# A change to a kernel

A Trainium2 kernel in raw Bass. Each change is traced through the code before it is run; then its result is given, and at the end why.

## The inputs

From the reference program:

~~~python
D_MODEL = 1024
BATCH = 1
SEQ = 512
DEPTH = 2
DEC_BATCH = 8
DEC_SEQ = 8
PAST_LEN = 4096
PAGE_SIZE = 128
N_EVEN = (DEPTH + 1) // 2
N_ODD = DEPTH // 2
HALF = D_MODEL // 2
MLSTM_HEADS = 4
MLSTM_HD = HALF // MLSTM_HEADS
RWKV_HD = 64
RWKV_HEADS = HALF // RWKV_HD
RWKV_W_LORA = 64
RWKV_A_LORA = 64
RWKV_G_LORA = 128
GLA_HEADS = 4
GLA_DK = HALF // 2 // GLA_HEADS
GLA_DV = HALF // GLA_HEADS
GLA_QK = GLA_HEADS * GLA_DK
GLA_GATE_RANK = 16
GLA_TAU = 16.0
S5_CH = HALF
S5_GROUP = 16
S5_GROUPS = S5_CH // S5_GROUP
S5_P = 64
D_FF = ((8 * D_MODEL // 3 + 255) // 256) * 256
CONV_W = 3
CHUNK = 64
EPS = 1e-6
RWKV_LN_EPS = 64e-5
M_INIT = -1e30
MLSTM_COLS = 4 * HALF + 2 * MLSTM_HEADS
RWKV_COLS = 3 * HALF + RWKV_W_LORA + RWKV_A_LORA + RWKV_G_LORA
EVEN_COLS = MLSTM_COLS + RWKV_COLS
GLA_COLS = 2 * GLA_QK + 2 * HALF + GLA_GATE_RANK
ODD_COLS = GLA_COLS + S5_CH
kernel_name = 'hybrid_mlstm_rwkv7_gla_s5_step'
~~~

The reference program's inputs, by name, type and shape:

~~~text
x_prompt: float32 [1, 512, 1024]
x_sample: float32 [8, 8, 1024]
state_mlstm_C: float32 [1, 8, 4, 128, 128]
state_mlstm_n: float32 [1, 8, 4, 128]
state_mlstm_m: float32 [1, 8, 4]
state_rwkv_S: float32 [1, 8, 8, 64, 64]
state_rwkv_shift: float32 [1, 8, 1792]
state_gla_S: float32 [1, 8, 4, 64, 128]
state_s5_re: float32 [1, 8, 32, 64]
state_s5_im: float32 [1, 8, 32, 64]
state_ffn_conv: float32 [2, 8, 2, 5632]
norm_mix: float32 [2, 1024]
norm_ffn: float32 [2, 1024]
norm_final: float32 [1024]
e_w_in: float32 [1, 1024, 3848]
e_b_if: float32 [1, 8]
e_mu: float32 [1, 1792]
e_w0: float32 [1, 512]
e_w_up: float32 [1, 64, 512]
e_a0: float32 [1, 512]
e_a_up: float32 [1, 64, 512]
e_g_up: float32 [1, 128, 512]
e_k_k: float32 [1, 512]
e_k_a: float32 [1, 512]
e_r_k: float32 [1, 512]
e_ln_m_g: float32 [1, 512]
e_ln_r_g: float32 [1, 512]
e_ln_r_b: float32 [1, 512]
e_w_out: float32 [1, 1024, 1024]
o_w_in: float32 [1, 1024, 2064]
o_a_up: float32 [1, 16, 256]
o_a_b: float32 [1, 256]
o_ln_g: float32 [1, 512]
o_lam_re: float32 [1, 32, 64]
o_lam_im: float32 [1, 32, 64]
o_log_step: float32 [1, 32]
o_b_re: float32 [1, 32, 64, 16]
o_b_im: float32 [1, 32, 64, 16]
o_c_re: float32 [1, 32, 16, 64]
o_c_im: float32 [1, 32, 16, 64]
o_d: float32 [1, 512]
o_w_glu: float32 [1, 512, 512]
o_w_out: float32 [1, 1024, 1024]
f_w_up: float32 [2, 1024, 5632]
f_conv_w: float32 [2, 3, 5632]
f_conv_b: float32 [2, 5632]
f_w_down: float32 [2, 2816, 1024]
~~~

## The kernel

This version passes the check below. Parts that the changes do not touch are left out, as marked.

~~~python
from contextlib import ExitStack
import numpy as np
import concourse.bass as bass
from concourse import mybir
from concourse.alu_op_type import AluOpType as ALU
F32 = mybir.dt.float32
ACT = mybir.ActivationFunctionType
AX = mybir.AxisListType
P = 128
D_MODEL, SEQ, DEC_BATCH, DEC_SEQ = 1024, 512, 8, 8
HALF = D_MODEL // 2
NSAMP = DEC_BATCH * DEC_SEQ
T = SEQ + NSAMP
TH = T // 2
KT = D_MODEL // P
D_FF = ((8 * D_MODEL // 3 + 255) // 256) * 256
FT = D_FF // P
# ... lines 18 to 21 left out
L = 128
LR = 64
NCH = SEQ // L
NCR = SEQ // LR
SG, SC, SP = 32, 16, 64
BL = 8
NB = T // BL
NBP = SEQ // BL
GRANK, GLA_TAU = 16, 16.0
# ... lines 31 to 37 left out
E_TILES = 30
O_TILES = 16
ADDS = ("e_out", "down0", "o_out", "down1")
# ... lines 41 to 46 stand in the diff
                  ("o_in", O_TILES), ("o_out", 8), ("ffn1", 2 * FT), ("down1", 8)):
    USE[_name] = _u
# ... lines 49 to 51 left out
for _name, _n in (("norm_mix", 16), ("norm_ffn", 16), ("norm_final", 8), ("mu", 14), ("w0", 4), ("a0", 4),
                  ("k_k", 4), ("k_a", 4), ("r_k", 4), ("ln_m_g", 4), ("ln_r_g", 4), ("ln_r_b", 4),
                  ("a_b", 2), ("o_ln_g", 4), ("o_d", 4), ("sgn", 1), ("b_if", 1)):
# ... lines 55 to 61 left out
for _name, _n in (("ident", 128), ("ones", 128), ("headones", 128), ("scan128", T), ("scan64", T),
                  ("mneg", 128), ("mneg_s", 64), ("gla", GLEV * 128), ("gla_s", 4 * 64),
                  ("rk", 5 * 64), ("rk_s", 5 * 64), ("seq", 8), ("idpair", 64), ("sel", 4 * 128)):
# ... lines 65 to 79 left out
    s, tt = i[:, None], i[None]
# ... lines 81 to 99 left out
class Chain:
    def __init__(self, eng, sem):
        self.eng, self.sem, self.n, self.i, self.per = eng, sem, 0, None, 0
    def __call__(self, ins):
        ins.then_inc(self.sem, 1)
        self.n += 1
        if self.i is None:
# ... lines 107 to 116 stand in the diff
    ctx = ExitStack()
# ... lines 118 to 123 stand in the diff
            def __init__(self):
                self.made = {}
            def __call__(self, name):
                if name not in self.made:
                    self.made[name] = sem(name)
# ... lines 129 to 137 stand in the diff
        ext = sb("ext", P, 2, 2 + SEQ + 10 * DEC_BATCH)
# ... lines 139 to 154 stand in the diff
            return v.rearrange(f"p ({' '.join(names)}) -> p {' '.join(names)}", **dict(zip(names[1:], shape[1:])))
# ... lines 156 to 161 left out
        ident, ones, headones = c_("ident", 128), c_("ones", 128), c_("headones", 128)
        sel = c_("sel", 512, 4).rearrange("p (h n) -> p h n", h=4)
        seqmask = c_("seq", 8)
        def tt(eng, out, a, b, op):
            return eng.tensor_tensor(out, a, b, op)
        def stt(out, a, s, b, op0, op1):
            return nc.vector.scalar_tensor_tensor(out=out, in0=a, scalar=s, in1=b, op0=op0, op1=op1)
        def bc(v, axis, n):
            v = v.unsqueeze(axis)
            shape = list(v.shape)
            shape[axis] = n
# ... lines 173 to 178 stand in the diff
        lora = at(W0, 2, 512)
        wif = at(W0 + 1024, KT, 36)
# ... lines 181 to 185 left out
        W2 = W1 + 8 * T
# ... lines 187 to 201 left out
        wlm = at(W4 + 128, 4, 8)
# ... lines 203 to 209 stand in the diff
        rkp = at(W1, 4, T)
# ... lines 211 to 214 left out
        PF = at(X0 + 1536, 2, 4, 64)
# ... lines 216 to 222 left out
        UVm = dring[:, 0:4096].rearrange("p (a q j n) -> p a q j n", a=2, q=4, j=8)
        actv = at(0, FT, T)
# ... lines 225 to 234 stand in the diff
        def all_free(eng, name, n):
            for s in range(2):
                eng.wait_ge(FREE[s], (USE[name] + n) // 2 + 1)
# ... lines 238 to 240 left out
        wad = at(10048, KT, GRANK)
# ... lines 242 to 263 left out
        ZZ = at(21504, 2, SG, NB)
# ... lines 265 to 268 left out
        gt = at(24064, SG, SC)
# ... lines 270 to 276 stand in the diff
        x0st = dring[:, 0:256].rearrange("p (g j) -> p g j", g=SG)
        x0sw = dring[:, 4352:4608].rearrange("p (g j) -> p g j", g=SG)
        SO = dring[:, 4608:4896].rearrange("p (g j) -> p g j", g=SG)
        st1 = dring[:, 4896:5152].rearrange("p (g j) -> p g j", g=SG)
        st2 = dring[:, 5152:5408].rearrange("p (g j) -> p g j", g=SG)
        tab = sqf[:, 0:768].rearrange("p (k g) -> p k g", g=SG)
        cur = sqf[:, 768:960].rearrange("p (a k g) -> p a k g", a=2, k=3)
# ... lines 284 to 292 left out
        def odd_sp(sp, stream, out):
# ... lines 294 to 297 left out
            sp.wait_ge(S("proj_done"), USE["o_in"] + O_TILES)
# ... lines 299 to 302 left out
            sp.dma_start(o["sG"], SSg).then_inc(S("sG_written"), 16)
            sp.wait_ge(S("ycat"), 12)
# ... lines 305 to 311 stand in the diff
                         up.rearrange("p a s b -> p a (s b)")).then_inc(S("u_scratched"), 16)
# ... lines 313 to 318 left out
            sp.wait_ge(S("s5_kc"), 8)
# ... lines 320 to 325 stand in the diff
            yv = y_scr.rearrange("(g c) t b -> t c g b", c=SC)
            for t in range(BL):
                sp.dma_start(yv[t], Yb[SC * t:SC * t + SC]).then_inc(S("y_scratched"), 16)
# ... lines 329 to 345 stand in the diff
            pool.wait_ge(S("s5_lam"), 1)
            neg = v_("sgn")
            chain(G.tensor_scalar(Gy[:, :, 0, :], BC4[:, 2], neg, -1.0, ALU.mult, ALU.mult))
            chain(G.tensor_scalar(gsw[:, 0], BC4[:, 3], neg, None, ALU.mult))
            for k in range(BL):
                g, sw, nsw = Gy[:, :, k, :], gsw[:, k % 2], gsw[:, (k + 1) % 2]
                r, i = bc(lr, 2, SC), bc(lis, 2, SC)
                chain(tt(G, Gy[:, :, k + 1, :], g, r, ALU.mult))
                chain(tt(G, gt, sw, i, ALU.mult))
                chain(tt(G, Gy[:, :, k + 1, :], Gy[:, :, k + 1, :], gt, ALU.subtract))
                chain(tt(G, nsw, sw, r, ALU.mult))
                chain(tt(G, gt, g, i, ALU.mult))
                tt(G, nsw, nsw, gt, ALU.add).then_inc(S("s5_g"), 1)
# ... lines 359 to 372 stand in the diff
                    last = mm(PP[2 + t][:, a, 0:TH], aup[:, t * P:(t + 1) * P], adown[:, a * TH:(a + 1) * TH])
# ... lines 374 to 377 left out
            for c in range(NCH + 1):
                n, c0 = (L, L * c) if c < NCH else (NSAMP, SEQ)
# ... lines 380 to 453 left out
            for b in range(8):
                if b >= 2:
                    pe.wait_ge(S("s5_zc"), b - 1)
                for e in range(4):
# ... lines 458 to 464 stand in the diff
                for e in range(4):
# ... lines 466 to 471 left out
            pe.wait_ge(S("glu_in"), 16)
            for m in range(4):
                for a in range(2):
                    for k in range(4):
# ... lines 476 to 485 stand in the diff
            evac("o_in", 2, 6, ACT.Copy, zo[:, 2:8, :])
            evac("o_in", 8, 4, ACT.Silu, zo[:, 8:12, :])
# ... lines 488 to 504 left out
            for c in range(NCH + 1):
                n, c0 = (L, L * c) if c < NCH else (NSAMP, SEQ)
# ... lines 507 to 516 left out
                act.sem_inc(S("hn_src"), 1)
# ... lines 518 to 524 stand in the diff
            A(t_c, t_c, ACT.Sin).then_inc(S("s5_trig"), 1)
            for b in range(8):
                act.wait_ge(S("s5_ft"), b + 1)
                A(FZT[:, 4 * b:4 * b + 4, :].rearrange("p a b -> p (a b)"), bank(b % 2), ACT.Copy).then_inc(
# ... lines 529 to 534 left out
            for b in range(8):
                act.wait_ge(S("s5_z"), b + 1)
                A(ZZ[:, 0, 4 * b:4 * b + 4, :].rearrange("p a b -> p (a b)"), bank(4 + b % 2)[:, 0:4 * NB],
                  ACT.Copy).then_inc(S("s5_zc"), 1)
            for b in range(8):
                act.wait_ge(S("s5_y"), b + 1)
                A(Yb[:, 4 * b:4 * b + 4, :].rearrange("p a b -> p (a b)"), bank(6 + b % 2)[:, 0:4 * NB],
                  ACT.Copy).then_inc(S("s5_yc"), 1)
# ... lines 543 to 545 left out
# ... lines 546 to 553 stand in the diff
                la, b_ = LA[:, t, :], BC[:, t, :]
                chain(stt(la, la, 0.0, b_, ALU.min, ALU.subtract))
# ... lines 556 to 626 left out
            for t in range(2):
# ... lines 628 to 630 left out
                tt(V, s4, s4, PP[t][:, :, :], ALU.add).then_inc(S("gs_st"), 1)
            head_norm("gn", zo[:, 0:4, :], LAX, GDV, mean=False)
            dve.wait_ge(S("sG_written"), 16)
            for h in range(4):
                stt(hT[:, h, :], zo[:, h, :], v_("o_ln_g", h), zo[:, 8 + h, :], ALU.mult,
                    ALU.mult).then_inc(S("ycat"), 1)
            dve.wait_ge(S("ycat"), 12)
# ... lines 638 to 644 stand in the diff
# ... lines 645 to 651 left out
                if shift:
# ... lines 653 to 659 stand in the diff
# ... lines 660 to 710 left out
            with dve.Fori(0, NBP // 2) as i:
                chain.loop(i, 8)
                for e in range(2):
                    z = ZZ[:, :, :, bass.ds(2 * i + e, 1)].rearrange("p k g a -> p k (g a)")
# ... lines 715 to 727 stand in the diff
# ... lines 728 to 731 left out
# ... lines 732 to 750 stand in the diff
                sp.dma_start(o[name], src).then_inc(S("out_written"), 16)
            sp.dma_start(cst[:], d["consts"]).then_inc(S("consts_in"), 16)
# ... lines 753 to 755 left out
            sp.dma_start(wif, d["w_if"]).then_inc(S("e_small_in"), 16)
# ... lines 757 to 773 left out
            sp.dma_start(o["sC"], Csf).then_inc(S("sC_written"), 16)
# ... lines 775 to 778 left out
            sp.wait_ge(S("rs_st"), 1)
# ... lines 780 to 786 stand in the diff
            if do_odd:
                odd_sp(sp, stream, out)
# ... lines 789 to 814 stand in the diff
                for k in range(KT):
                    pe.wait_ge(S("sq_ready"), 8 * n + k + 1)
# ... lines 817 to 844 stand in the diff
# ... lines 845 to 853 left out
            def mlstm():
# ... lines 855 to 870 left out
                for c in range(NCH + 1):
                    n, c0 = (L, L * c) if c < NCH else (NSAMP, SEQ)
# ... lines 873 to 928 left out
            def rwkv():
# ... lines 930 to 1088 left out
                for p in range(RP):
                    pe.wait_ge(S("rw_bonusc"), p + 1)
                    for a in range(2):
                        last = mm(PP[p][:, a, 0:TH], lora[:, 1, p * P:(p + 1) * P], zr[:, 13, a * TH:(a + 1) * TH])
# ... lines 1093 to 1118 stand in the diff
        def _(act):
            A = nc.scalar.activation
            chain = Chain(act, S("act_chain"))
            def norm(n):
                for k in range(KT):
                    if n == 0:
                        act.wait_ge(S("x_in"), 16 * KT)
                    else:
                        act.wait_ge(FREE[k % 2], USE[ADDS[n - 1]] // 2 + k // 2 + 2)
                    if 8 * n + k >= 2:
                        act.wait_ge(S("sq_used"), 8 * n + k - 1)
# ... lines 1130 to 1135 stand in the diff
                        act.wait_ge(S("proj_done"), 2 * i + (USE[name] + j0 + s + 1))
                        out = dst[:, bass.ds(2 * i + s, 1), :].rearrange("p a n -> p (a n)")
                        A(halves(out), pair(s), func, scale=scale).then_inc(FREE[s], 1)
            def to_ext(s, lead):
                e = ext[:, s, :]
                A(e[:, lead:lead + TH], PP[s][:, 0, 0:TH], ACT.Copy)
                A(e[:, lead + TH:lead + SEQ], PP[s][:, 1, 0:SEQ - TH], ACT.Copy)
                samp = e[:, lead + SEQ:lead + SEQ + (8 + lead) * 8].rearrange("p (j n) -> p j n", j=8)
                return A(samp[:, :, lead:lead + 8],
                         PP[s][:, 1, SEQ - TH:TH].rearrange("p (j n) -> p j n", j=8), ACT.Copy)
            def head_norm(nm, src, sqs, n, eps, mean=True):
                for h in range(4):
                    act.wait_ge(S("hn_xc" if mean else "hn_src"), HN[nm] + h + 1)
                    A(sqs[:, h, :], src[:, h, :], ACT.Square).then_inc(S("hn_sq"), 1)
                for h in range(4):
                    act.wait_ge(S("hn_var"), HN[nm] + h + 1)
# ... lines 1152 to 1165 stand in the diff
            chain(A(halves(r_f), PP[2][32:36, :, 0:TH], ACT.Identity, bias=v_("b_if", rows=4, r0=32)))
# ... lines 1167 to 1182 left out
            for c in range(NCH + 1):
                n, c0 = (L, L * c) if c < NCH else (NSAMP, SEQ)
# ... lines 1185 to 1231 left out
            for c in range(NCR + 1):
                if c >= 2:
                    act.wait_ge(S("rk_s"), c - 1)
                for q in range(2):
                    act.wait_ge(S("rk_tok"), 2 * c + q + 1)
                    A(tok[:, c % 2, 2 * q:2 * q + 2, :, :].rearrange("p a b c -> p (a b c)"), bank(4)[:, 0:384],
                      ACT.Copy).then_inc(S("rk_tokc"), 1)
# ... lines 1239 to 1242 left out
            r1_copy(NCR)
# ... lines 1244 to 1254 stand in the diff
        def _(dve):
            V = nc.vector
            chain = Chain(dve, S("dve_chain"))
            def norm(n, vname, k0, out=None):
                dve.wait_ge(S("rms_sqrt"), n + 1)
                chain(V.reciprocal(rstd[:, :], rstd[:, :]))
# ... lines 1261 to 1266 stand in the diff
                        dve.wait_ge(S("proj_done"), 2 * i + (USE[name] + s + 1))
                        x = xT[:, bass.ds(2 * i + s, 1), :].rearrange("p a n -> p (a n)")
                        tt(V, halves(x), pair(s), halves(x), ALU.add).then_inc(FREE[s], 1)
            def head_norm(nm, src, sqs, n, mean=True):
# ... lines 1271 to 1275 left out
                for h in range(4):
# ... lines 1277 to 1288 stand in the diff
                        samp = e[:, 2 + SEQ:2 + SEQ + 80].rearrange("p (j n) -> p j n", j=8)
                        par = convp[:, l, :].rearrange("p (t s k) -> p t s k", s=2, k=4)[
                            :, bass.ds(i, 1), s, :].rearrange("p a k -> p (a k)")
                        cin = convin.rearrange("p (t s) k -> p t s k", s=2)[:, bass.ds(i, 1), s, :].rearrange(
                            "p a k -> p (a k)").rearrange("p (j n) -> p j n", j=8)
                        cout = convout.rearrange("p (t s) k -> p t s k", s=2)[:, bass.ds(i, 1), s, :].rearrange(
                            "p a k -> p (a k)")
                        chain(V.tensor_copy(samp[:, :, 0:2], cin))
                        c = cv[:, s, :]
                        cs = c[:, SEQ:T].rearrange("p (j n) -> p j n", j=8)
                        V.tensor_scalar(c[:, 0:SEQ], e[:, 0:SEQ], par[:, 0:1], par[:, 3:4], ALU.mult, ALU.add)
                        chain(V.tensor_scalar(cs, samp[:, :, 0:8], par[:, 0:1], par[:, 3:4], ALU.mult, ALU.add))
                        for k in (1, 2):
                            stt(c[:, 0:SEQ], e[:, k:k + SEQ], par[:, k:k + 1], c[:, 0:SEQ], ALU.mult, ALU.add)
                            ins = stt(cs, samp[:, :, k:k + 8], par[:, k:k + 1], cs, ALU.mult, ALU.add)
                            if k == 1 or s == 0:
                                chain(ins)
                            else:
                                ins.then_inc(S("gate_conv"), 1)
                        V.tensor_copy(cout[:, 0:2], e[:, SEQ:SEQ + 2])
                        V.tensor_copy(cout[:, 2:18].rearrange("p (j n) -> p j n", j=8),
                                      samp[:, :, 8:10]).then_inc(S(f"ext_free{s}"), 1)
# ... lines 1311 to 1317 stand in the diff
                chain(V.tensor_tensor_scan(r_B, c_("scan128", T, 4), r_f, 0.0, ALU.mult, ALU.add))
                dve.wait_ge(S("e_small_in"), 80)
# ... lines 1320 to 1375 left out
            def mlstm():
# ... lines 1377 to 1386 left out
                for c in range(NCH + 1):
                    n, c0 = (L, L * c) if c < NCH else (NSAMP, SEQ)
# ... lines 1389 to 1475 left out
            def rwkv():
# ... lines 1477 to 1485 left out
                def level(c, k):
                    top = 5 if c < NCR else 2
                    for q in range(2):
# ... lines 1489 to 1494 left out
                        else:
                            dst = new[:, :, 1, :] if k < top else PF[:, c % 2, 2 * q:2 * q + 2, :]
# ... lines 1497 to 1537 left out
                for p in range(RP):
                    dve.wait_ge(S("rw_gate"), p + 1)
                    tt(V, halves(hT[:, 4 + p, :]), halves(yr[:, p, :]), pair(p), ALU.mult).then_inc(S("ycat"), 1)
            sq_tmp = sq
            for s in range(2):
                dve.sem_inc(FREE[s], 1)
            dve.wait_ge(S("vec_in"), 16)
# ... lines 1545 to 1562 stand in the diff
def _tiles(w):
# ... lines 1564 to 1569 left out
def host_arrays(x_prompt, x_sample, state_mlstm_C, state_mlstm_n, state_mlstm_m, state_rwkv_S, state_rwkv_shift,
# ... lines 1571 to 1585 left out
    wif = np.zeros((D_MODEL, 36), np.float32)
    wif[:, 0:4], wif[:, 32:36] = w[:, m4:m4 + 4], w[:, m4 + 4:m4 + 8]
    d["w_if"] = wif.reshape(KT, P, 36).transpose(1, 0, 2)
    d["w_down"] = np.concatenate([_tiles(a) for a in f_w_down])
# ... lines 1590 to 1661 left out
    return tuple(np.ascontiguousarray(a) for a in out)
~~~

## The check

Each version is built for the chip and then run in the instruction-level simulator with its race detector on. The run must end, and the outputs must be finite and agree with the reference within bounds. A version can fail by a data race, a semaphore race, a deadlock, NaN or inf, wrong values, a read of memory that it has not written, or a refusal by the build. The simulator fills memory that was never written with NaN and refuses most reads of bytes that still belong to an earlier tile.

## Change 1, to the kernel above

~~~diff
--- before.py
+++ after.py
@@ -41,6 +41,17 @@
 RUNS = {"e_in": (0, E_TILES), "e_out": (30, 8), "ffn0": (38, 2 * FT),
         "o_in": (38 + 2 * FT, O_TILES), "o_out": (54 + 2 * FT, 8), "ffn1": (62 + 2 * FT, 2 * FT)}
 W_TILES = 62 + 4 * FT
+DCH = ((0, 8), (8, 7), (15, 7))
+CHUNK0 = {}
+_u = 0
+for _name, _n in (("e_in", E_TILES), ("e_out", 8), ("ffn0", 2 * FT), ("down0", 24),
+                  ("o_in", O_TILES), ("o_out", 8), ("ffn1", 2 * FT), ("down1", 24)):
+    CHUNK0[_name] = _u
+    _u += _n
+SPLIT = {"e_in": 0, "e_out": 1, "ffn0": 2, "o_in": 3, "o_out": 4, "ffn1": 5}
+NEXT = {"e_in": "e_out", "e_out": "ffn0", "ffn0": "down0", "down0": "o_in", "o_in": "o_out", "o_out": "ffn1",
+        "ffn1": "down1", "down1": None}
+AHEAD = FT - KT
 USE = {}
 _u = 0
 for _name, _n in (("e_in", E_TILES), ("e_out", 8), ("ffn0", 2 * FT), ("down0", 8),
@@ -107,10 +118,12 @@
             self.eng.wait_ge(self.sem, self.n)
         else:
             self.eng.wait_ge(self.sem, self.i * self.per + self.n)
-    def loop(self, i, per):
+    def loop(self, i, per, first=0):
         self.i, self.per, self.start = i, per, self.n
+        self.n -= per * first
+        self.first = first
     def end_loop(self, times):
-        assert self.n - self.start == self.per, (self.n - self.start, self.per)
+        assert self.n + self.per * self.first - self.start == self.per, (self.n - self.start, self.per)
         self.n = self.start + self.per * times
         self.i = None
 def program(nc, d, o, stages):
@@ -118,6 +131,10 @@
     with ctx:
         def sb(name, *shape):
             return ctx.enter_context(nc.sbuf_tensor(name, list(shape), F32))
+        def both(name, *shape):
+            with nc.sbuf_tensor(name + "_r", list(shape), mybir.dt.float32r) as rounded:
+                pass
+            return sb(name, *shape), rounded
         def sem(name):
             return ctx.enter_context(nc.semaphore(name))
         class Sems:
@@ -129,9 +146,9 @@
                 return self.made[name]
         S = Sems()
         xT = sb("xT", P, KT, T)
-        hT = sb("hT", P, KT, T)
+        hT, hT_r = both("hT", P, KT, T)
         w_ring = sb("w_ring", P, 2, KT * P)
-        down_ring = sb("down_ring", P, 2, FT * P)
+        dual, dual_r = both("dual", P, 5632)
         cst = sb("cst", P, NCONST)
         vec = sb("vec", P, NVEC)
         convp = sb("convp", P, 2, CONVC)
@@ -139,16 +156,21 @@
         rstd = sb("rstd", P, T)
         sq = sb("sq", P, 2, T)
         NA = 28600
+        R0, R1_ = (0, 12672), (15896, 12672)
+        with nc.sbuf_tensor("arena_r0", [P, R0[1]], mybir.dt.float32r) as arena_r0:
+            with nc.sbuf_tensor("gap", [P, R1_[0] - R0[1]], F32):
+                with nc.sbuf_tensor("arena_r1", [P, R1_[1]], mybir.dt.float32r) as arena_r1:
+                    pass
         arena = sb("arena", P, NA)
         PP = [ctx.enter_context(nc.psum_tensor(f"PP{i}", [P, 2, 512], F32)) for i in range(4)]
         def bank(b, n=512):
             return PP[b // 2][:, b % 2, 0:n]
         def pair(i):
             return PP[i][:, :, 0:TH]
-        def at(off, *shape):
+        def at(off, *shape, mem=None):
             n = int(np.prod(shape))
             assert off + n <= NA, (off, n)
-            v = arena[:, off:off + n]
+            v = (arena if mem is None else mem)[:, off:off + n]
             if len(shape) == 1:
                 return v
             names = [f"a{i}" for i in range(len(shape))]
@@ -173,6 +195,10 @@
             return v.to_broadcast(shape)
         def mm(out, lhsT, rhs, start=True, stop=True):
             return nc.tensor.matmul(out, lhsT, rhs, start=start, stop=stop)
+        def mm3(out, w, w_low, x, x_low, start, stop):
+            mm(out, w, x, start, False)
+            mm(out, w, x_low, False, False)
+            return mm(out, w_low, x, False, stop)
         zm = at(0, 16, T)
         zr = at(9216, 14, T)
         W0 = 9216 + 14 * T
@@ -203,7 +229,26 @@
         r_mp, r_rl, r_dec, r_m0, r_mo = (rsm[0:4, k, :] for k in range(5))
         Cs = hT[:, :, :].rearrange("p a b -> p (a b)")[:, 0:4128].rearrange("p (h j n) -> p h j n", h=4, j=8)
         Csf = hT[:, :, :].rearrange("p a b -> p (a b)")[:, 0:4128].rearrange("p (g n) -> p g n", n=129)
-        dring = down_ring[:, :, :].rearrange("p a b -> p (a b)")
+        dring = dual[:, :]
+        class Rounded:
+            def __init__(self, f, r):
+                self.f, self.r = f, r
+        def on(where, off, *shape):
+            n = int(np.prod(shape))
+            if where == DUAL:
+                return Rounded(at(off, *shape, mem=dual), at(off, *shape, mem=dual_r))
+            r, base = (arena_r0, 0) if off < R1_[0] else (arena_r1, R1_[0])
+            assert off - base + n <= R1_[1]
+            return Rounded(at(off, *shape), at(off - base, *shape, mem=r))
+        DUAL, ARENA = 0, 1
+        w_hi, w_lo = (on(DUAL, o, 2, KT * P) for o in (0, 2 * KT * P))
+        wif_hi = on(DUAL, 5248, KT, 36)
+        wif_lo = on(ARENA, W2 + 6 * T, KT, 36)
+        wad_hi, wad_lo = (on(DUAL, 5248 + KT * GRANK * k, KT, GRANK) for k in range(2))
+        H_HI = {"e_in": [on(ARENA, W2 + T * k, T) for k in range(6)] + [on(DUAL, 4096 + T * k, T)
+                                                                      for k in range(2)]}
+        for name_, off in (("e_out", 4608), ("ffn0", 15896), ("o_in", 22848), ("o_out", 4608), ("ffn1", 15896)):
+            H_HI[name_] = [on(ARENA, off + T * k, T) for k in range(KT)]
         Km = dring[0:64, 0:4096].rearrange("p (h j n) -> p h j n", h=4, j=8)
         AR = at(0, 4, 2, T)
         BK = at(4608, 4, 2, T)
@@ -225,10 +270,11 @@
         cv = at(12672, 3, T)
         convin = at(14400, 2 * FT, 16)
         convout = at(15104, 2 * FT, 18)
+        act_lo = on(ARENA, 0, FT, T)
+        act_hi = on(ARENA, 15896, FT, T)
         block = ctx.enter_context(nc.Block())
         do_odd = stages > 1
         WL = [S("w_landed0"), S("w_landed1")]
-        DL = [S("down_landed0"), S("down_landed1")]
         FREE = [S("psum_free0"), S("psum_free1")]
         runs = ["e_in", "e_out", "ffn0"] + (["o_in", "o_out", "ffn1"] if do_odd else [])
         last_tile = RUNS[runs[-1]][0] + RUNS[runs[-1]][1]
@@ -270,7 +316,7 @@
         XX = at(26112, SG, NB + 1)
         BC4 = at(26112, 4, SG, SC)
         up = dring[:, 0:4 * T].rearrange("p (a s b) -> p a s b", a=4, s=BL)
-        wglu = dring[:, 2304:4352].rearrange("p (k n) -> p k n", k=4)
+        wglu = at(9216, 4, HALF)
         LAX = at(14784, 4, T)
         Yf_tok = at(0, 4, T)
         sgl = at(2304, 4, T)
@@ -305,7 +351,6 @@
             sp.wait_ge(S("out_written"), 16 * 6)
             sp.dma_start(tab[:, 0:3, :], d["s5_lam"]).then_inc(S("s5_in"), 16)
             sp.dma_start(BC4, d["s5_bc"]).then_inc(S("s5_in"), 16)
-            sp.dma_start(wglu, d["w_glu"]).then_inc(S("glu_in"), 16)
             sp.dma_start(x0sw, d["s5_x0"][:, 1]).then_inc(S("x0_in"), 16)
             sp.wait_ge(S("s5_up"), 1)
             sp.dma_start(u_scr.rearrange("(a p) s b -> p a (s b)", p=P),
@@ -320,6 +365,7 @@
             for s in range(BL):
                 sp.dma_start(Mt[SC * s:SC * s + SC, :, SC * s:P], Kb[:, :, 0:P - SC * s]).then_inc(S("M_in"), 16)
             sp.wait_ge(S("s5_zc"), 8)
+            sp.dma_start(wglu, d["w_glu"]).then_inc(S("glu_in"), 16)
             for r in range(2):
                 sp.dma_start(ZZ[64 * r:64 * r + 64, 1], ZZ[64 - 64 * r:128 - 64 * r, 0]).then_inc(S("zsw_in"), 16)
             sp.wait_ge(S("s5_yc"), 8)
@@ -329,17 +375,20 @@
             sp.wait_ge(S("y_scratched"), 16 * BL)
             sp.dma_start(Yf.rearrange("p a s b -> p a (s b)"),
                          y_scr.rearrange("(a p) s b -> p a (s b)", p=P)).then_inc(S("Y_in"), 16)
-            sp.wait_ge(S("s5_so"), 1)
+            sp.wait_ge(S("s5_scan"), 1)
             out("s5", SO)
             stream("o_out")
+            sp.wait_ge(S("proj_done"), USE["ffn1"])
+            sp.wait_ge(S("out_written"), 16 * 7)
+            sp.dma_start(convin, d["conv_state"][1]).then_inc(S("convin_in"), 16)
             stream("ffn1")
+            stream("down1")
             for s in range(2):
                 sp.wait_ge(S(f"ext_free{s}"), 1 + 7 + 2 * FT)
             out("conv1", convout)
             sp.wait_ge(S("h_ready"), 40)
             out("y", hT[:])
-        def odd_pool(pool):
-            chain = Chain(pool, S("pool_chain"))
+        def odd_pool(pool, chain):
             G = nc.gpsimd
             pool.wait_ge(S("ycat"), 12)
             G.memset(Mt.rearrange("p a b -> p (a b)"), 0.0).then_inc(S("s5_mzero"), 1)
@@ -359,14 +408,15 @@
                 pool.wait_ge(S("s5_g"), k + 1)
         def odd_pe(pe, norm, project, head_norm):
             norm(2)
-            pe.wait_ge(S("h_ready"), 24)
-            pe.wait_ge(S("o_small_in"), 32)
+            pe.wait_ge(S("h_lo"), 32)
+            pe.wait_ge(S("small_split"), 2)
             for a in range(2):
+                h = slice(a * TH, (a + 1) * TH)
                 for k in range(KT):
-                    last = mm(PP[2][0:GRANK, a, 0:TH], wad[:, k, :], hT[:, k, a * TH:(a + 1) * TH], k == 0,
-                              k == KT - 1)
+                    last = mm3(PP[2][0:GRANK, a, 0:TH], wad_hi.r[:, k, :], wad_lo.r[:, k, :],
+                               H_HI["o_in"][k].r[:, h], hT_r[:, k, h], k == 0, k == KT - 1)
             last.then_inc(S("ad_done"), 1)
-            project("o_in", hT)
+            project("o_in")
             pe.wait_ge(S("ad_copied"), 1)
             for t in range(2):
                 for a in range(2):
@@ -458,7 +508,7 @@
                     last = mm(bank(4 + b % 2)[:, e * NB:(e + 1) * NB], FZT[:, 4 * b + e, :], Ub[:, 4 * b + e, :])
                 last.then_inc(S("s5_z"), 1)
             pe.wait_ge(S("M_in"), 16 * BL)
-            pe.wait_ge(S("s5_scan"), 1)
+            pe.wait_ge(S("s5_scan"), 2)
             for b in range(8):
                 if b >= 2:
                     pe.wait_ge(S("s5_yc"), b - 1)
@@ -476,10 +526,10 @@
                         last = mm(PP[m][:, a, 0:TH], wglu[:, k, m * P:(m + 1) * P], Yf_tok[:, k, a * TH:(a + 1) * TH],
                                   k == 0, k == 3)
                 last.then_inc(S("s5_glu"), 1)
-            pe.wait_ge(S("ycat"), 16)
-            project("o_out", hT)
-        def odd_act(act, A, chain, norm, evac, head_norm):
+            project("o_out")
+        def odd_act(act, A, chain, norm, evac, head_norm, split_h):
             norm(2)
+            split_h("o_in")
             act.wait_ge(S("ad_done"), 1)
             A(halves(adown), PP[2][0:GRANK, :, 0:TH], ACT.Copy).then_inc(S("ad_copied"), 1)
             evac("o_in", 0, 2, ACT.Copy, zo[:, 0:2, :], GDK ** -0.5)
@@ -518,7 +568,7 @@
             head_norm("gn", zo[:, 0:4, :], LAX, GDV, EPS, mean=False)
             act.wait_ge(S("ycat"), 12)
             act.wait_ge(S("s5_in"), 32)
-            A(t_s, l_st, ACT.Exp).then_inc(S("s5_step"), 1)
+            A(t_s, l_st, ACT.Exp).then_inc(S("s5_trig"), 1)
             act.wait_ge(S("s5_ab"), 1)
             A(t_er, t_a, ACT.Exp)
             A(t_s, t_s, ACT.Sin)
@@ -546,8 +596,10 @@
             for m in range(4):
                 act.wait_ge(S("s5_glu"), m + 1)
                 A(halves(sgl[:, m, :]), pair(m), ACT.Sigmoid).then_inc(S("s5_sig"), 1)
-        def odd_dve(dve, V, chain, norm, residual, head_norm):
+            split_h("o_out")
+        def odd_dve(dve, V, chain, norm, residual, head_norm, split_h):
             norm(2, "norm_mix", 8)
+            split_h("o_in")
             dve.wait_ge(S("out_written"), 16 * 5)
             for t in range(2):
                 dve.wait_ge(S("gl_sp"), t + 1)
@@ -638,7 +690,7 @@
             for k in range(4):
                 last = V.tensor_copy(up[:, k], zo[:, 12 + k, :].rearrange("p (b s) -> p s b", s=BL))
             last.then_inc(S("s5_up"), 1)
-            dve.wait_ge(S("s5_step"), 1)
+            dve.wait_ge(S("s5_trig"), 1)
             chain(tt(V, t_a, l_re, t_s, ALU.mult))
             chain(tt(V, t_b, l_im, t_s, ALU.mult))
             for out, shift in ((t_s, 0.0), (t_c, np.pi / 2)):
@@ -653,7 +705,7 @@
                     ins.then_inc(S("s5_ab"), 1)
                 else:
                     chain(ins)
-            dve.wait_ge(S("s5_trig"), 1)
+            dve.wait_ge(S("s5_trig"), 2)
             chain(tt(V, lr, t_er, t_c, ALU.mult))
             chain(tt(V, li, t_er, t_s, ALU.mult))
             V.tensor_scalar(lis, li, v_("sgn"), None, ALU.mult).then_inc(S("s5_lam"), 1)
@@ -715,13 +767,13 @@
                     dst = XX[:, :, bass.ds(2 * i + e + 1, 1)].rearrange("p g a -> p (g a)")
                     step(cur[:, e], cur[:, 1 - e], z, dst)
                 chain.end_loop(NBP // 2)
-            V.tensor_copy(SO[:, :, 0], cur[:, 0, 0, :]).then_inc(S("s5_end"), 1)
+            V.tensor_copy(SO[:, :, 0], cur[:, 0, 0, :])
             dve.wait_ge(S("x0_in"), 32)
             x0 = x0st
             tt(V, st1, x0, bc(lr8, 2, 8), ALU.mult)
             chain(tt(V, st2, x0sw, bc(lis8, 2, 8), ALU.mult))
             chain(tt(V, st1, st1, st2, ALU.add))
-            tt(V, SO[:, :, 1:9], st1, ZZ[:, 0, :, NBP:NB], ALU.add).then_inc(S("s5_so"), 1)
+            tt(V, SO[:, :, 1:9], st1, ZZ[:, 0, :, NBP:NB], ALU.add).then_inc(S("s5_scan"), 1)
             V.tensor_copy(XX[:, :, NBP:NB], x0).then_inc(S("s5_scan"), 1)
             dve.wait_ge(S("Y_in"), 16)
             dve.wait_ge(S("s5_y"), 8)
@@ -732,19 +784,50 @@
             for m in range(4):
                 dve.wait_ge(S("s5_sig"), m + 1)
                 tt(V, hT[:, 4 + m, :], Yf_tok[:, m, :], sgl[:, m, :], ALU.mult).then_inc(S("ycat"), 1)
+            split_h("o_out")
             residual("o_out")
         @block.sync
         def _(sp):
             def stream(name):
-                t0, n = RUNS[name]
-                n = min(n, last_tile - t0 - 2)
-                if n <= 0:
+                c0 = CHUNK0[name]
+                if name in RUNS:
+                    t0, n = RUNS[name]
+                    with sp.Fori(0, (n - 2) // 2) as i:
+                        for s in range(2):
+                            sp.wait_ge(S("w_split"), 2 * i + (c0 + s + 1))
+                            sp.dma_start(w_ring[:, s, :], d["w"][bass.ds(2 * i + (t0 + 2 + s), 1)].rearrange(
+                                "a p n -> p (a n)")).then_inc(WL[s], 16)
+                    done = c0 + n
+                else:
+                    l = int(name[4:])
+                    def load(e, i):
+                        tile, j = e // 3, e % 3
+                        k0, nk = DCH[j]
+                        if i is None:
+                            sp.wait_ge(S("w_split"), c0 + e - 1)
+                            src = d["w_down"][8 * l + tile, :, k0 * P:(k0 + nk) * P]
+                        else:
+                            sp.wait_ge(S("w_split"), 6 * i + (c0 + e - 1))
+                            src = d["w_down"][bass.ds(2 * i + (8 * l + tile), 1), :, k0 * P:(k0 + nk) * P].rearrange(
+                                "a p n -> p (a n)")
+                        sp.dma_start(w_ring[:, e % 2, 0:nk * P], src).then_inc(WL[e % 2], 16)
+                    with sp.Fori(0, 3) as i:
+                        for e in range(2, 8):
+                            load(e, i)
+                    for e in range(20, 24):
+                        load(e, None)
+                    done = c0 + 24
+                nxt = NEXT[name]
+                if nxt is None:
                     return
-                with sp.Fori(0, n // 2) as i:
-                    for s in range(2):
-                        sp.wait_ge(S("proj_done"), 2 * i + (USE[name] + s + 1))
-                        sp.dma_start(w_ring[:, s, :], d["w"][bass.ds(2 * i + (t0 + 2 + s), 1)].rearrange(
-                            "a p n -> p (a n)")).then_inc(WL[s], 16)
+                for s in range(2):
+                    sp.wait_ge(S("w_split"), done + s - 1)
+                    if nxt in RUNS:
+                        sp.dma_start(w_ring[:, s, :], d["w"][RUNS[nxt][0] + s]).then_inc(WL[s], 16)
+                    else:
+                        k0, nk = DCH[s]
+                        sp.dma_start(w_ring[:, s, 0:nk * P], d["w_down"][8 * int(nxt[4:]), :, k0 * P:(k0 + nk) * P]
+                                     ).then_inc(WL[s], 16)
             nout = [0]
             def out(name, src):
                 nout[0] += 16
@@ -780,7 +863,10 @@
             sp.dma_start(o["sS"], SS).then_inc(S("sS_written"), 16)
             stream("e_out")
             sp.wait_ge(S("sS_written"), 16)
+            sp.wait_ge(S("proj_done"), USE["ffn0"])
+            sp.dma_start(convin, d["conv_state"][0]).then_inc(S("convin_in"), 16)
             stream("ffn0")
+            stream("down0")
             for s in range(2):
                 sp.wait_ge(S(f"ext_free{s}"), 1 + 7 + FT)
             out("conv0", convout)
@@ -789,26 +875,62 @@
             if not do_odd:
                 all_free(sp, "down0", 8)
                 out("y", xT[:])
-            sp.wait_ge(S("sC_written"), 16)
+            for n in ("sC_written", "sS_written", "sG_written"):
+                sp.wait_ge(S(n), 16)
             sp.wait_ge(S("out_written"), nout[0])
         @block.gpsimd
         def _(pool):
+            G = nc.gpsimd
+            chain = Chain(pool, S("pool_chain"))
+            def split(w, hi, lo, sem):
+                one = ones[:, 0:w.shape[1]] if len(w.shape) == 3 else ones[:, 0:1]
+                one = bc(ones[:, 0:1], 1, w.shape[1]) if len(w.shape) == 3 else one
+                chain(tt(G, hi.r, w, one.to_broadcast(list(w.shape)), ALU.mult))
+                tt(G, lo.r, w, hi.r, ALU.subtract).then_inc(sem, 1)
+            def chunk(s, n=KT * P):
+                hi, lo = (Rounded(v.f[:, s, 0:n], v.r[:, s, 0:n]) for v in (w_hi, w_lo))
+                split(w_ring[:, s, 0:n], hi, lo, S("w_split"))
+            def project(name, first=0):
+                with pool.Fori(first, RUNS[name][1] // 2) as i:
+                    chain.loop(i, 2, first)
+                    for s in range(2):
+                        pool.wait_ge(WL[s], 16 * i + 16 * (CHUNK0[name] // 2 + 1))
+                        pool.wait_ge(S("proj_done"), 2 * i + (USE[name] + s - 1))
+                        chunk(s)
+                    chain.end_loop(RUNS[name][1] // 2 - first)
             def down(l):
-                pool.wait_ge(S("proj_done"), USE["e_out" if l == 0 else "o_out"] + 8)
-                if l == 1:
-                    pool.wait_ge(S("out_written"), 16 * 7)
-                pool.dma_start(convin, d["conv_state"][l]).then_inc(S("convin_in"), 16)
-                for s in range(2):
-                    pool.dma_start(down_ring[:, s, :], d["w_down"][8 * l + s]).then_inc(DL[s], 16)
-                with pool.Fori(0, 3) as i:
-                    for s in range(2):
-                        pool.wait_ge(S("proj_done"), 2 * i + (USE[f"down{l}"] + s + 1))
-                        pool.dma_start(down_ring[:, s, :], d["w_down"][bass.ds(2 * i + (8 * l + 2 + s), 1)].rearrange(
-                            "a p n -> p (a n)")).then_inc(DL[s], 16)
+                pool.wait_ge(S("proj_done"), USE[f"down{l}"] - 1)
+                with pool.Fori(0, 4) as i:
+                    chain.loop(i, 6)
+                    for e in range(6):
+                        tile, j = e // 3, e % 3
+                        pool.wait_ge(WL[e % 2], 48 * i + 16 * (CHUNK0[f"down{l}"] // 2 + e // 2 + 1))
+                        if j == 1:
+                            pool.wait_ge(S("proj_done"), 2 * i + (USE[f"down{l}"] + tile))
+                        else:
+                            pool.wait_ge(S("chunk_used"), 4 * i + (16 * l + 2 * tile + (j == 2)))
+                        chunk(e % 2, DCH[j][1] * P)
+                    chain.end_loop(4)
+            pool.wait_ge(S("consts_in"), 16)
+            pool.wait_ge(S("e_small_in"), 16 * 5)
+            split(wif, wif_hi, wif_lo, S("small_split"))
+            for s in range(2):
+                pool.wait_ge(WL[s], 16)
+                chunk(s)
+            project("e_in", 1)
+            pool.wait_ge(S("rs_st"), 1)
+            project("e_out")
+            project("ffn0")
             down(0)
-            if do_odd:
-                odd_pool(pool)
-                down(1)
+            pool.wait_ge(S("chunk_used"), 16)
+            pool.wait_ge(S("o_small_in"), 32)
+            split(wad, wad_hi, wad_lo, S("small_split"))
+            project("o_in")
+            odd_pool(pool, chain)
+            pool.wait_ge(S("s5_scan"), 2)
+            project("o_out")
+            project("ffn1")
+            down(1)
         @block.tensor
         def _(pe):
             def norm(n):
@@ -817,28 +939,38 @@
                     for a in range(2):
                         last = mm(PP[3][:, a, 0:TH], ones, sq[:, k % 2, a * TH:(a + 1) * TH], k == 0, k == KT - 1)
                     last.then_inc(S("sq_used"), 1)
-            def project(name, rhs):
+            def project(name):
                 t0, n = RUNS[name]
+                pe.wait_ge(S("h_lo"), 8 * (SPLIT[name] + 1))
                 with pe.Fori(0, n // 2) as i:
                     for s in range(2):
-                        pe.wait_ge(WL[s], 16 * i + 16 * (t0 // 2 + 1))
+                        pe.wait_ge(S("w_split"), 2 * i + (CHUNK0[name] + s + 1))
                         pe.wait_ge(FREE[s], i + (USE[name] // 2 + 1))
                         for a in range(2):
+                            h = slice(a * TH, (a + 1) * TH)
                             for k in range(KT):
-                                last = mm(PP[s][:, a, 0:TH], w_ring[:, s, k * P:(k + 1) * P],
-                                          rhs[:, k, a * TH:(a + 1) * TH], k == 0, k == KT - 1)
+                                c = slice(k * P, (k + 1) * P)
+                                last = mm3(PP[s][:, a, 0:TH], w_hi.r[:, s, c], w_lo.r[:, s, c],
+                                           H_HI[name][k].r[:, h], hT_r[:, k, h], k == 0, k == KT - 1)
                         last.then_inc(S("proj_done"), 1)
             def down(l):
-                pe.wait_ge(S("act_ready"), FT * (l + 1))
+                c0 = CHUNK0[f"down{l}"]
                 with pe.Fori(0, 4) as i:
                     for s in range(2):
-                        pe.wait_ge(DL[s], 16 * i + 16 * (4 * l + 1))
                         pe.wait_ge(FREE[s], i + (USE[f"down{l}"] // 2 + 1))
-                        for a in range(2):
-                            for k in range(FT):
-                                last = mm(PP[s][:, a, 0:TH], down_ring[:, s, k * P:(k + 1) * P],
-                                          actv[:, k, a * TH:(a + 1) * TH], k == 0, k == FT - 1)
-                        last.then_inc(S("proj_done"), 1)
+                        for j, (k0, nk) in enumerate(DCH):
+                            c = (3 * s + j) % 2
+                            pe.wait_ge(S("w_split"), 6 * i + (c0 + 3 * s + j + 1))
+                            pe.wait_ge(S("act_lo"), FT * l + (AHEAD if k0 + nk <= AHEAD else FT if k0 + nk == FT
+                                                              else k0 + nk))
+                            for a in range(2):
+                                h = slice(a * TH, (a + 1) * TH)
+                                for k in range(k0, k0 + nk):
+                                    b = slice((k - k0) * P, (k - k0 + 1) * P)
+                                    last = mm3(PP[s][:, a, 0:TH], w_hi.r[:, c, b], w_lo.r[:, c, b],
+                                               act_hi.r[:, (k + KT) % FT, h], act_lo.r[:, k, h], k == 0,
+                                               k == FT - 1)
+                            last.then_inc(S("proj_done" if j == 2 else "chunk_used"), 1)
             def head_norm(nm, src, sqs, avg, mean=True):
                 if mean:
                     for h in range(4):
@@ -1093,26 +1225,25 @@
                     last.then_inc(S("rw_gate"), 1)
             pe.wait_ge(S("consts_in"), 16)
             norm(0)
-            pe.wait_ge(S("h_ready"), 8)
-            pe.wait_ge(S("e_small_in"), 16 * 5)
+            pe.wait_ge(S("h_lo"), 8)
+            pe.wait_ge(S("small_split"), 1)
             for a in range(2):
+                h = slice(a * TH, (a + 1) * TH)
                 for k in range(KT):
-                    last = mm(PP[2][0:36, a, 0:TH], wif[:, k, :], hT[:, k, a * TH:(a + 1) * TH], k == 0, k == KT - 1)
+                    last = mm3(PP[2][0:36, a, 0:TH], wif_hi.r[:, k, :], wif_lo.r[:, k, :],
+                               H_HI["e_in"][k].r[:, h], hT_r[:, k, h], k == 0, k == KT - 1)
             last.then_inc(S("gates_done"), 1)
-            project("e_in", hT)
+            project("e_in")
             mlstm()
             rwkv()
-            pe.wait_ge(S("ycat"), 8)
-            project("e_out", hT)
+            project("e_out")
             norm(1)
-            pe.wait_ge(S("h_ready"), 16)
-            project("ffn0", hT)
+            project("ffn0")
             down(0)
             if do_odd:
                 odd_pe(pe, norm, project, head_norm)
                 norm(3)
-                pe.wait_ge(S("h_ready"), 32)
-                project("ffn1", hT)
+                project("ffn1")
                 down(1)
                 norm(4)
         @block.scalar
@@ -1130,6 +1261,14 @@
                     A(sq[:, k % 2, :], xT[:, k, :], ACT.Square).then_inc(S("sq_ready"), 1)
                 act.wait_ge(S("sq_used"), 8 * n + 8)
                 A(halves(rstd[:, :]), pair(3), ACT.Sqrt, scale=1.0 / D_MODEL, bias=EPS).then_inc(S("rms_sqrt"), 1)
+            def split_h(name):
+                q = SPLIT[name]
+                for k in range(KT):
+                    if name[1:] == "_out":
+                        act.wait_ge(S("ycat"), (0 if name == "e_out" else 8) + k + 1)
+                    else:
+                        act.wait_ge(S("h_ready"), 8 * {"e_in": 0, "ffn0": 1, "o_in": 2, "ffn1": 3}[name] + k + 1)
+                    A(H_HI[name][k].r, hT[:, k, :], ACT.Copy).then_inc(S("h_hi"), 1)
             def evac(name, j0, n, func, dst, scale=1.0):
                 with act.Fori(0, n // 2) as i:
                     for s in range(2):
@@ -1152,14 +1291,25 @@
                     A(halves(sqs[:, h, :]), pair(h), ACT.Sqrt, scale=1.0 / n, bias=eps).then_inc(S("hn_std"), 1)
             def ffn(l):
                 base = USE[f"ffn{l}"]
-                with act.Fori(0, FT) as i:
-                    for s in range(2):
-                        act.wait_ge(S("proj_done"), 2 * i + (base + s + 1))
-                        act.wait_ge(S(f"ext_free{s}"), i + (1 + 7 + FT * l))
-                        to_ext(s, 2).then_inc(FREE[s], 1)
-                    act.wait_ge(S("gate_conv"), i + (1 + FT * l))
-                    A(cv[:, 2, :], cv[:, 1, :], ACT.Silu).then_inc(S("silu_done"), 1)
+                for first, end in ((0, AHEAD), (AHEAD, FT)):
+                    with act.Fori(first, end) as i:
+                        for s in range(2):
+                            act.wait_ge(S("proj_done"), 2 * i + (base + s + 1))
+                            act.wait_ge(S(f"ext_free{s}"), i + (1 + 7 + FT * l))
+                            to_ext(s, 2).then_inc(FREE[s], 1)
+                        act.wait_ge(S("gate_conv"), i + (1 + FT * l))
+                        A(cv[:, 2, :], cv[:, 1, :], ACT.Silu).then_inc(S("silu_done"), 1)
+                        if end == AHEAD:
+                            act.wait_ge(S("act_ready"), i + (1 + FT * l))
+                            src, dst = (v[:, bass.ds(i + o, 1), :].rearrange("p a n -> p (a n)")
+                                        for v, o in ((actv, 0), (act_hi.r, KT)))
+                            A(dst, src, ACT.Copy).then_inc(S("act_hi"), 1)
+                act.wait_ge(S("proj_done"), base + 2 * FT)
+                for k in range(AHEAD, FT):
+                    act.wait_ge(S("act_ready"), k + 1 + FT * l)
+                    A(act_hi.r[:, k - AHEAD, :], actv[:, k, :], ACT.Copy).then_inc(S("act_hi"), 1)
             norm(0)
+            split_h("e_in")
             act.wait_ge(S("vec_in"), 16)
             act.wait_ge(S("gates_done"), 1)
             A(halves(r_i), PP[2][0:4, :, 0:TH], ACT.Identity, bias=v_("b_if", rows=4))
@@ -1244,11 +1394,15 @@
             u_copy(NCR)
             y_copy(NCR)
             head_norm("rn", yr, AR[:, :, 0, :], RHD, RWKV_EPS)
+            split_h("e_out")
             norm(1)
+            act.wait_ge(S("out_written"), 16 * 4)
+            split_h("ffn0")
             ffn(0)
             if do_odd:
-                odd_act(act, A, chain, norm, evac, head_norm)
+                odd_act(act, A, chain, norm, evac, head_norm, split_h)
                 norm(3)
+                split_h("ffn1")
                 ffn(1)
                 norm(4)
         @block.vector
@@ -1261,6 +1415,10 @@
                 for k in range(KT):
                     stt(hT[:, k, :], xT[:, k, :], v_(vname, k0 + k), rstd[:, :], ALU.mult,
                         ALU.mult).then_inc(S("h_ready"), 1)
+            def split_h(name):
+                for k in range(KT):
+                    dve.wait_ge(S("h_hi"), 8 * SPLIT[name] + k + 1)
+                    tt(V, hT_r[:, k, :], hT[:, k, :], H_HI[name][k].r, ALU.subtract).then_inc(S("h_lo"), 1)
             def residual(name):
                 with dve.Fori(0, 4) as i:
                     for s in range(2):
@@ -1277,12 +1435,9 @@
                     dve.wait_ge(S("hn_std"), HN[nm] + h + 1)
                     chain(V.reciprocal(sqs[:, h, :], sqs[:, h, :]))
                     chain(tt(V, src[:, h, :], src[:, h, :], sqs[:, h, :], ALU.mult))
-            def ffn(l):
+            def conv_pair(l, i):
                 base = USE[f"ffn{l}"] // 2
-                dve.wait_ge(S("convin_in"), 16 * (l + 1))
-                chain(V.memset(ext[:, :, 0:2], 0.0))
-                with dve.Fori(0, FT) as i:
-                    chain.loop(i, 7)
+                if True:
                     for s in range(2):
                         dve.wait_ge(FREE[s], i + (base + 2))
                         e = ext[:, s, :]
@@ -1311,7 +1466,23 @@
                     dve.wait_ge(S("silu_done"), i + (1 + FT * l))
                     out = actv[:, bass.ds(i, 1), :].rearrange("p a n -> p (a n)")
                     tt(V, out, cv[:, 0, :], cv[:, 2, :], ALU.mult).then_inc(S("act_ready"), 1)
-                    chain.end_loop(FT)
+            def ffn(l):
+                chain(V.memset(ext[:, :, 0:2], 0.0))
+                dve.wait_ge(S("convin_in"), 16 * (l + 1))
+                for first, end in ((0, AHEAD), (AHEAD, FT)):
+                    with dve.Fori(first, end) as i:
+                        chain.loop(i, 7, first)
+                        conv_pair(l, i)
+                        if end == AHEAD:
+                            dve.wait_ge(S("act_hi"), i + (1 + FT * l))
+                            lo, x, hi = (v[:, bass.ds(i + o, 1), :].rearrange("p a n -> p (a n)")
+                                         for v, o in ((act_lo.r, 0), (actv, 0), (act_hi.r, KT)))
+                            tt(V, lo, x, hi, ALU.subtract).then_inc(S("act_lo"), 1)
+                        chain.end_loop(end - first)
+                for k in range(AHEAD, FT):
+                    dve.wait_ge(S("act_hi"), k + 1 + FT * l)
+                    tt(V, act_lo.r[:, k, :], actv[:, k, :], act_hi.r[:, k - AHEAD, :],
+                       ALU.subtract).then_inc(S("act_lo"), 1)
             def mlstm_rows():
                 dve.wait_ge(S("ml_softplus"), 1)
                 chain(stt(r_f, r_f, 0.0, r_B, ALU.min, ALU.subtract))
@@ -1545,18 +1716,22 @@
             dve.wait_ge(S("consts_in"), 16)
             dve.wait_ge(S("x_in"), 16 * KT)
             norm(0, "norm_mix", 0)
+            split_h("e_in")
             mlstm_rows()
             token_shift()
             mlstm()
             rwkv_prep()
             rwkv()
+            split_h("e_out")
             residual("e_out")
             norm(1, "norm_ffn", 0)
+            split_h("ffn0")
             ffn(0)
             residual("down0")
             if do_odd:
-                odd_dve(dve, V, chain, norm, residual, head_norm)
+                odd_dve(dve, V, chain, norm, residual, head_norm, split_h)
                 norm(3, "norm_ffn", 8)
+                split_h("ffn1")
                 ffn(1)
                 residual("down1")
                 norm(4, "norm_final", 0)
~~~

### Trace

1. Hunks in order.
 - Tables: `DCH`, `CHUNK0`, `SPLIT`, `NEXT`, `AHEAD` = 14.
 - `Chain.loop` gains `first`.
 - `both`: `hT`/`hT_r`, `dual`/`dual_r` (5632 columns). `arena_r0` and `arena_r1` overlay the arena; `down_ring` and `DL` go.
 - `mm3`: three matmuls. `H_HI`, `w_hi`, `w_lo`, wif and wad halves, `act_hi`, `act_lo`.
 - S5: `wglu` moves to arena 9216; `s5_so`, `s5_end`, `s5_step` go, folded into `s5_scan` and `s5_trig`.
 - SP `stream`: down chunks, prefetch of the next run, conv_state loads.
 - Pool splits weights; PE waits on `w_split`, `h_lo`, `act_lo` and raises `chunk_used`; ACT and DVE split activations and cut the ffn loop at 14.

2. Space. `dual` is 5632*4 = 22528 bytes, and `down_ring` was 2*22*128*4 = 22528, so there is no growth. The overlays are made before `arena` in nested contexts: 12672 columns, a gap of 15896-12672 = 3224, then 12672, ending at 28568 under 28600. In bytes the pieces are 50688 and 12896, both multiples of 32. `on` picks base 0 or 15896, so the rounded names start on the arena's own columns if the allocator adds no larger padding.

3. Does slot parity hold? `CHUNK0` is 0, 30, 38, 82, 106, 122, 130, 174, all even, so slot = chunk % 2. In a run, SP loads tile 2+2i+s after `2 * i + (c0 + s + 1)`; at i=0, s=0 that means chunk c0 has been split. The prefetch waits `done + s - 1`, the split of the slot's last chunk. In down, chunk e waits `c0 + e - 1`, which covers chunk e-2. The loop covers 2..19, then 20..23 close tiles 6 and 7.

4. Pool reading `w_ring`: `16 * i + 16 * (CHUNK0[name] // 2 + 1)` is one landing per slot per pair. Down: three per slot per trip, `48 * i` plus `e // 2 + 1`; e=5 gives 3. The landing counts agree.

5. Can Pool overwrite `w_hi` under PE? In `project`, e_in i=1, s=0 waits proj_done 1, tile 0 finished. e_out i=0 waits 29 and 30: tiles 28 and 29. In down tile t: j=0 must follow tile t-1's j=1, chunk_used 2t, and the code gives 4i+2*tile. j=1 must follow tile t-1's last chunk, proj_done USE+t; given. j=2 follows the same tile's j=0, 2t+1; given. At t=0, j=0 the leading wait `USE - 1` frees slot 0. Into o_in, slot 0's last user is tile 7 j=1, which `pool.wait_ge(S("chunk_used"), 16)` covers; slot 1 waits proj_done USE. Every reuse is ordered.

6. The Pool chain. After wif and two chunks n = 3. `loop(i, 2, 1)` sets n = 1; the first chunk makes n = 2 and waits 2*1+2 = 4, the fourth increment. The assertion gives 3+2-3 = 2, and the end is 3+28. Each second op reads `hi.r` only after the chain wait, and touches the same partitions. For DVE, the ffn body still chains 4+3 = 7; at first = 14, n drops 98 and the wait regains it through i.

7. PE operands. `mm3` passes `start` only to the first product and `stop` to the last; each half `a` has its own bank of 288 columns, so no group clears another's bits (the Trainium skill's PSUM page makes `first_mm` clear a whole bank on its quadrants). Both sides of every product are float32r views, written under those names by Pool, ACT or DVE. Pool's operands are all SBUF, as the engine requires.

8. In-place low halves. DVE writes `hT_r[:, k]` from `hT[:, k]` after `h_hi` 8*SPLIT+k+1, so ACT has read the full value. SPLIT order matches both programs: e_in, e_out, ffn0, o_in, o_out, ffn1. For `_out` runs ACT waits ycat k+1 or 8+k+1, in heads' order. Could ycat 9 overwrite hT while o_in reads it? DVE first waits `sG_written`, issued after SP's `USE["o_in"] + O_TILES`; closed.

9. ffn halves. `H_HI["ffn0"]` fills `act_hi` slots 0..7. Tiles 0..13 go to slots 8..21 during projection. Tiles 14..21 go to 0..7 after `proj_done` base+44. PE reads `(k + KT) % FT`: k=13 gives 21, k=14 gives 0. Chunk waits on `act_lo` are 14, 15 and 22. Trip i: DVE act_ready, ACT act_hi, DVE act_lo; no cycle, since ACT waits act_ready after giving silu_done. The late ACT wait needs only PE's ffn tiles, whose FREE increments precede it.

10. Dual aliasing. Pool writes 0..4096 plus 5248 up. Km and UVm lie in 0..4096; e_out splitting waits `rs_st`, whose writer is not printed. In S5, `x0st` (0..256) is last read by the XX copy that makes `s5_scan` 2, and Pool waits 2. SO starts at 4608, beyond the weight halves, so its DMA may overlap o_out safely. SP's wait for 1 is met only by DVE's SO write, after the column 0 copy on the same queue. `s5_trig` likewise counts 1 at Exp, 2 at the second Sin, both ACT.

11. `wglu` at 9216..11264 is loaded after `s5_zc` 8, when PE has read all of FZT for z. Whose bytes 9216 are lies in omitted lines; PE waits `glu_in` 16 before use. conv_state moves to SP behind `proj_done` USE and, for layer 1, `out_written` 112, s5 being the seventh output. DVE's waits of 16 and 32 match.

12. The arena homes of `H_HI`. e_in sits at W2, e_out at 4608 (BK's place, finished before the split), ffn0 at 15896 behind `out_written` 64, o_in at 22848 after down0's residual. Does something else write W2 during e_in, or does the sS DMA still read 15896 up when ACT splits ffn0? ACT has no wait on `sS_written`. The locations of SS and of the row buffers are in omitted lines, so neither question can be turned into a fault.

13. Deadlock across streams: SP finishes each run before prefetching the next, and in `project` and `down` Pool waits on landings and PE progress. Pool's wait for `o_small_in` falls before o_in, and PE formerly waited on it at the same point. No cycle appears.

14. Weighing: every printed count, slot and alias closes. The riskiest new access is Pool overwriting `w_hi` while PE streams down chunks; the `chunk_used` and `proj_done` waits in `down` close it. What remains is a possible race at an `H_HI` home whose neighbours are not printed. The forecast is a pass.

Verdict before the run: it passes the check (chance of passing: 71 in 100).

### Result

The version passed the check.

## Why change 1 passed

A near version read memory that it had not written, or went out of bounds:

~~~text
RuntimeError: Attempt to read data for sbuf tensor dual (id: 11) accessed memory that's potentially conflicting with
  - dual_r (line 135, 
~~~

From that version to this one:

~~~diff
--- before.py
+++ after.py
@@ -884,6 +884,8 @@
             chain = Chain(pool, S("pool_chain"))
             def split(w, hi, lo, sem):
-                chain(G.tensor_copy(hi.r, w))
-                tt(G, lo.r, w, hi.f, ALU.subtract).then_inc(sem, 1)
+                one = ones[:, 0:w.shape[1]] if len(w.shape) == 3 else ones[:, 0:1]
+                one = bc(ones[:, 0:1], 1, w.shape[1]) if len(w.shape) == 3 else one
+                chain(tt(G, hi.r, w, one.to_broadcast(list(w.shape)), ALU.mult))
+                tt(G, lo.r, w, hi.r, ALU.subtract).then_inc(sem, 1)
             def chunk(s, n=KT * P):
                 hi, lo = (Rounded(v.f[:, s, 0:n], v.r[:, s, 0:n]) for v in (w_hi, w_lo))
@@ -910,4 +912,5 @@
                         chunk(e % 2, DCH[j][1] * P)
                     chain.end_loop(4)
+            pool.wait_ge(S("consts_in"), 16)
             pool.wait_ge(S("e_small_in"), 16 * 5)
             split(wif, wif_hi, wif_lo, S("small_split"))
@@ -1416,5 +1419,5 @@
                 for k in range(KT):
                     dve.wait_ge(S("h_hi"), 8 * SPLIT[name] + k + 1)
-                    tt(V, hT_r[:, k, :], hT[:, k, :], H_HI[name][k].f, ALU.subtract).then_inc(S("h_lo"), 1)
+                    tt(V, hT_r[:, k, :], hT[:, k, :], H_HI[name][k].r, ALU.subtract).then_inc(S("h_lo"), 1)
             def residual(name):
                 with dve.Fori(0, 4) as i:
@@ -1474,10 +1477,10 @@
                             dve.wait_ge(S("act_hi"), i + (1 + FT * l))
                             lo, x, hi = (v[:, bass.ds(i + o, 1), :].rearrange("p a n -> p (a n)")
-                                         for v, o in ((act_lo.r, 0), (actv, 0), (act_hi.f, KT)))
+                                         for v, o in ((act_lo.r, 0), (actv, 0), (act_hi.r, KT)))
                             tt(V, lo, x, hi, ALU.subtract).then_inc(S("act_lo"), 1)
                         chain.end_loop(end - first)
                 for k in range(AHEAD, FT):
                     dve.wait_ge(S("act_hi"), k + 1 + FT * l)
-                    tt(V, act_lo.r[:, k, :], actv[:, k, :], act_hi.f[:, k - AHEAD, :],
+                    tt(V, act_lo.r[:, k, :], actv[:, k, :], act_hi.r[:, k - AHEAD, :],
                        ALU.subtract).then_inc(S("act_lo"), 1)
             def mlstm_rows():
~~~

The easiest break is the two names over one set of bytes. `both` gives `dual` (float32) and `dual_r` (float32r) the same columns, and `arena_r0`, `arena_r1` do the same for parts of `arena`. Pool, ACT and DVE write the rounded halves through `.r`.

The near version then formed the low half from `hi.f`, so it read under `dual` bytes just written under `dual_r`. Its message says that a read of `dual` meets memory potentially conflicting with `dual_r`. The message is cut off and gives no instruction. The likely reader is Pool's `split`.

The passing version keeps one name per value: `tt(G, lo.r, w, hi.r, ALU.subtract)` in `split`, and `H_HI[name][k].r` and `act_hi.r` on DVE. Bytes are now read back under the name that wrote them.

The deciding rule, that in the simulator most reads must use the tensor last written there, is inferred from the message and from the check's refusal of most reads of bytes that still belong to an earlier tile. The same edit replaces `tensor_copy` by a multiply with ones. The message does not explain that, and no version with only one of the two edits is shown; the replaced copy read `w`, which lies in `w_ring` or the arena and not in `dual`. Whether the `.f` read would harm a chip was not run.

The trace in hindsight. Steps 6 and 7 come nearest to the deciding point: `hi.r` is read after the chain wait, and the matmul operands are "written under those names". Neither asks what a read through `.f` would do, and step 14 ranks the `w_hi` overwrite as the riskiest access instead.

The chunk, slot and chain counts of steps 3 to 6 and the `act_lo` waits of step 9 recount as given. Steps 2, 10, 11 and 12 rest partly on left-out lines or allocator behaviour; the pass settles those doubts for the simulator only.

To carry over. When a change lays a float32r name over float32 bytes, list for each written half every later read and check that it uses the name that last wrote those bytes, the subtraction for the low half included.
